# A change to a kernel

A Trainium2 kernel in raw Bass. Each change is traced through the code before it is run; then its result is given, and at the end why.

## The inputs

From the reference program:

~~~python
D_MODEL = 1024
BATCH = 1
SEQ = 2048
DEPTH = 1
D_MIX = D_MODEL
GLA_HEADS = 4
GLA_DV = 128
GLA_DK = 64
GLA_KEY = GLA_HEADS * GLA_DK
GLA_VAL = GLA_HEADS * GLA_DV
GATE_RANK = 16
GATE_TAU = 16.0
CHUNK = 64
CONV_CH = D_MIX - GLA_VAL
CONV_GROUPS = 8
CONV_W = 31
D_FF = 4 * D_MODEL
EPS = 1e-6
OFF_Q = 0
OFF_K = OFF_Q + GLA_KEY
OFF_V = OFF_K + GLA_KEY
OFF_G = OFF_V + GLA_VAL
OFF_A = OFF_G + GLA_VAL
OFF_C = OFF_A + GATE_RANK
D_IN = OFF_C + 2 * CONV_CH
kernel_name = "hybrid_gla_conformer_conv_block"
_drawn_inputs = setup_inputs
def setup_inputs(seed: int = 0) -> dict:
    key = jax.random.key(seed)
    ks = jax.random.split(key, 16)
    f32 = jnp.float32
    nrm = lambda k, shape, s: jax.random.normal(k, shape, f32) * s
    return {
        "x": jax.random.normal(ks[0], (BATCH, SEQ, D_MODEL), f32),
        "norm1_g": 1.0 + nrm(ks[1], (DEPTH, D_MODEL), 0.02),
        "w_in": nrm(ks[2], (DEPTH, D_MODEL, D_IN), D_MODEL ** -0.5),
        "w_gate_up": nrm(ks[3], (DEPTH, GATE_RANK, GLA_KEY), GATE_RANK ** -0.5),
        "b_gate": nrm(ks[4], (DEPTH, GLA_KEY), 0.1),
        "gla_norm_g": 1.0 + nrm(ks[5], (DEPTH, GLA_DV), 0.02),
        "conv_w": nrm(ks[6], (DEPTH, CONV_W, CONV_CH), CONV_W ** -0.5),
        "conv_b": nrm(ks[7], (DEPTH, CONV_CH), 0.02),
        "conv_norm_g": 1.0 + nrm(ks[8], (DEPTH, CONV_CH), 0.02),
        "conv_norm_b": nrm(ks[9], (DEPTH, CONV_CH), 0.02),
        "w_out": nrm(ks[10], (DEPTH, D_MIX, D_MODEL), D_MIX ** -0.5),
        "norm2_g": 1.0 + nrm(ks[11], (DEPTH, D_MODEL), 0.02),
        "w_mlp_in": nrm(ks[12], (DEPTH, D_MODEL, D_FF), D_MODEL ** -0.5),
        "w_mlp_out": nrm(ks[13], (DEPTH, D_FF, D_MODEL), D_FF ** -0.5),
        "final_norm_g": 1.0 + nrm(ks[14], (D_MODEL,), 0.02),
    }
def setup_inputs(seed=0):
    import zlib
    import numpy as np
    out = dict(_drawn_inputs(seed))
    spreads = {}
    factors = {'norm1_g': 2.837,
     'b_gate': 3.227,
     'gla_norm_g': 6.154,
     'conv_b': 12.181,
     'conv_norm_g': 46.253,
     'conv_norm_b': 46.171,
     'norm2_g': 9.822,
     'final_norm_g': 8.237}
    for name, (base, spread) in spreads.items():
        noise = np.random.default_rng([zlib.crc32(name.encode()), seed]).standard_normal(out[name].shape)
        drawn = base * np.exp(spread * noise) if base else spread * noise
        out[name] = __import__('jax').numpy.asarray(drawn.astype(out[name].dtype))
    for name, factor in factors.items():
        out[name] = (out[name] * factor).astype(out[name].dtype)
    return out
~~~

## The kernel

This version passes the check below. Parts that the changes do not touch are left out, as marked.

~~~python
from contextlib import ExitStack
import concourse.bass as bass
from concourse import mybir
F32 = mybir.dt.float32
F32R = mybir.dt.float32r
BF16 = mybir.dt.bfloat16
I32 = mybir.dt.int32
ALU = mybir.AluOpType
ACT = mybir.ActivationFunctionType
P = 128
D_MODEL = 1024
SEQ = 2048
HEADS = 4
DV = 128
DK = 64
KEY = HEADS * DK
VAL = HEADS * DV
RANK = 16
TAU = 16.0
CONV_CH = D_MODEL - VAL
CONV_GROUP = CONV_CH // 8
TAPS = 31
HALO = TAPS - 1
D_FF = 4 * D_MODEL
EPS = 1e-6
OFF_Q = 0
OFF_K = OFF_Q + KEY
OFF_V = OFF_K + KEY
OFF_G = OFF_V + VAL
OFF_A = OFF_G + VAL
OFF_C = OFF_A + RANK
KT = D_MODEL // P
BLK = 512
NB = SEQ // BLK
TT = BLK // P
CT = CONV_CH // P
PAIRS = HEADS // 2
LEVELS = [64, 32, 16, 8, 4, 2, 1]
NL = len(LEVELS)
NE = NL + 2
UNIT = 512
STAGES = 4
SLOTS = 4
CONV_UNITS = 2 * 2 * CT
FRONT_UNITS = CONV_UNITS + 2 * (KEY // P) * 2 + KT + 2 * HEADS
OUT_UNITS = 2 * KT
BLOCK_UNITS = FRONT_UNITS + OUT_UNITS
OUT_END = BLOCK_UNITS - CONV_UNITS
HALF = 1024
NH = SEQ // HALF
HT = HALF // P
FC = 256
FT = FC // P
NF = D_FF // FC
def three_products(nc, out, w_hi, w_lo, x_hi, x_lo, first, last):
    nc.tensor.matmul(out, w_hi, x_hi, start=first, stop=False)
    nc.tensor.matmul(out, w_hi, x_lo, start=False, stop=False)
    return nc.tensor.matmul(out, w_lo, x_hi, start=False, stop=last)
def block_steps(mix, nxt):
    before = (lambda *x: [x]) if mix else (lambda *x: [])
    unit = 0
    def take(name, arg, n):
        nonlocal unit
        unit += n
        return (name, arg, unit - n, n)
# ... lines 66 to 120 left out
    at = fill[0][2]
# ... lines 122 to 159 left out
EARLY_STEPS = 2
EARLY_TAPS = 16
ALL_TAPS = TAPS * CT
V_GLA = 13
GLA_SPAN = 8
GLA_SPAN_SHORT = 5.5
GN_UNITS = [0.5, 2, 3.6]
CN_UNITS = [2, 4, 5, 6, 7, 8, 9, 11, 13]
def mixer_block(nc, x, norm1_g, w_in, w_gate_up, b_gate, gla_norm_g, conv_w, conv_b,
                conv_norm_g, conv_norm_b, w_out, h_dram):
    with ExitStack() as ctx:
        def sb(name, shape, dt=F32):
            return ctx.enter_context(nc.sbuf_tensor(name, shape, dt))
        def sem(name):
            return ctx.enter_context(nc.semaphore(name))
# ... lines 175 to 228 left out
        acc = ctx.enter_context(nc.psum_tensor("acc", [P, 8, 512], F32))
# ... lines 230 to 278 left out
        FIRST = first_steps()
        START = block_steps(False, True)
        BODY = block_steps(True, True)
        END = block_steps(True, False)
        LAST = last_steps()
        def base(b):
            if isinstance(b, int) and b <= 0:
                return 0 if b < 0 else CONV_UNITS
            return b * BLOCK_UNITS if not (isinstance(b, int) and b == NB) else NB * BLOCK_UNITS - OUT_UNITS
        def run(eng, do):
            for s in FIRST:
                do(s, -1)
            for s in START:
                do(s, 0)
            with eng.Fori(1, NB - 1) as b:
                for s in BODY:
                    do(s, b)
            for s in END:
                do(s, NB - 1)
            for s in LAST:
                do(s, NB)
        LAST_UNIT = NB * BLOCK_UNITS
        assert all(n % STAGES == 0 for n in (CONV_UNITS, FRONT_UNITS, OUT_UNITS))
        LOWS = 2 * TT
        def first(b):
            return isinstance(b, int) and b <= 0
        def pair(step):
            return range(step[1] * 2, step[1] * 2 + 2)
# ... lines 307 to 309 left out
        h_t = h_dram.rearrange("(n p) d -> p n d", p=P)
# ... lines 311 to 323 left out
        STREAMS = [sources(steps) for steps in (FIRST, START, BODY, END, LAST)]
        assert [len(u) for u in STREAMS] == [CONV_UNITS, FRONT_UNITS, BLOCK_UNITS, OUT_END, OUT_UNITS]
        @block.sync
        def _(sp):
            def load(n, src, before):
                if before is not None:
                    sp.wait_ge(w_lo_ok, before)
                dst = w_raw[:, n % STAGES, :]
                if len(src.shape) == 3:
                    dst = dst.rearrange("p (k e) -> p k e", e=P)
                sp.dma_start(dst, src).then_inc(w_ld[n % STAGES], 16)
            def load_ahead(b, i):
                n = i + SLOTS + STAGES
# ... lines 337 to 344 left out
            def x_load(b, t):
                if not (isinstance(b, int) and b == 0 and t < 2):
                    sp.wait_ge(xt_pe, b * 2 * TT + 2 * (t - 1))
                if isinstance(b, int):
                    src = x_t[:, b * TT + t, :]
                else:
                    src = x_t[:, bass.ds(b * TT + t, 1), :].rearrange("p a d -> p (a d)")
                sp.dma_start(x_nat[:, t % 2, :], src).then_inc(x_ld[t % 2], 16)
            def tok(ap, b, half):
                if isinstance(b, int):
                    return ap[:, b * TT:b * TT + TT, half * 512:half * 512 + 512]
                return ap[:, bass.ds(b * TT, TT), half * 512:half * 512 + 512]
            def res_load(m, half):
                sp.wait_ge(h_st, (m * 2 + half + 1) * 16)
                if half == 0:
                    sp.wait_ge(x_ssq, NB * TT if isinstance(m, int) else (m + 3) * TT)
                sp.dma_start(res[:, :, :], tok(x_t, m, half)).then_inc(res_ld, 16)
            def h_store(m, half):
                sp.wait_ge(sum_ok, m * LOWS + (half + 1) * TT)
                sp.dma_start(tok(h_t, m, half), res[:, :, :]).then_inc(h_st, 16)
# ... lines 365 to 396 left out
            def mk(ins):
                n_made[0] += 1
                ins.then_inc(made, 1)
# ... lines 400 to 430 left out
            def split_lo(g, slot, stage):
                pool.wait_ge(w_hi_ok, g + 1)
                nc.gpsimd.tensor_tensor(w_lo[:, slot, :], w_raw[:, stage, :], w_hi[:, slot, :].bitcast(F32),
                                        ALU.subtract).then_inc(w_lo_ok, 1)
            def split_next(b, i):
                n = i + SLOTS
                if isinstance(b, int) and base(b) + n >= LAST_UNIT:
                    return
                split_lo(base(b) + n, n % SLOTS, n % STAGES)
# ... lines 440 to 505 left out
            def split_hi(g, slot, stage, b, n):
                act.wait_ge(w_ld[stage], (stage_round(b, n) + 1) * 16)
                if not (isinstance(g, int) and g < SLOTS):
                    act.wait_ge(w_used, g - SLOTS + 1)
                nc.scalar.activation(w_hi[:, slot, :], w_raw[:, stage, :], ACT.Copy).then_inc(w_hi_ok, 1)
            def stage_round(b, n):
                if isinstance(b, int):
                    return (base(b) + n) // STAGES
                return b * (BLOCK_UNITS // STAGES) + n // STAGES
            def split_next(b, i):
                n = i + SLOTS
                if isinstance(b, int) and base(b) + n >= LAST_UNIT:
                    return
                split_hi(base(b) + n, n % SLOTS, n % STAGES, b, n)
# ... lines 520 to 672 left out
            def carry_wait():
                nc.vector.tensor_copy(pace[:, :], one_col[:, :])
# ... lines 675 to 845 left out
            def weights(b, i):
                pe.wait_ge(w_lo_ok, base(b) + i + 1)
# ... lines 848 to 1031 left out
CONSTS = 16 * (1 + 1 + 2 + 4 + 1)
MADE = 12 + P // CONV_GROUP + 1 + 2 * NL
QK_BANK = [1, 1, 1, 0]
G_BANK = [1, 0, 1, 0]
X_BANKS = [(4, 5), (0, 1), (0, 1), (4, 5)]
OUT_BANK = [(4, 5, 0, 1), (0, 1, 4, 5)]
V_BANK = [1, 0, 4, 5]
GN_BANK = [2, 3, 6, 7]
CN_BANK = [4, 5, 4, 5]
def mlp_block(nc, h_dram, norm2_g, w_mlp_in, w_mlp_out, final_norm_g, out):
    with ExitStack() as ctx:
        def sb(name, shape, dt=F32):
            return ctx.enter_context(nc.sbuf_tensor(name, shape, dt))
        def sem(name):
            return ctx.enter_context(nc.semaphore(name))
        h_sb = sb("h_sb", [P, HT, D_MODEL])
        hn = sb("hn", [P, 2, D_MODEL])
        m_junk = sb("m_junk", [P, D_MODEL], BF16)
        g2_row = sb("g2_row", [P, D_MODEL])
        gf_row = sb("gf_row", [P, D_MODEL])
        m_ssq = sb("m_ssq", [P, HT])
        m_rstd = sb("m_rstd", [P, HT])
# ... lines 1054 to 1056 left out
        m_ident = sb("m_ident", [P, P])
        hT_hi = sb("hT_hi", [P, KT, HALF], F32R)
        hT_lo = sb("hT_lo", [P, KT, HALF], F32R)
        raw = sb("raw", [P, 2 * FT, D_MODEL])
        m_hi = sb("m_hi", [P, 2 * FT, D_MODEL], F32R)
        m_lo = sb("m_lo", [P, 2 * FT, D_MODEL], F32R)
        relu = sb("relu", [P, 2 * FT, 512])
        ff_hi = sb("ff_hi", [P, FT, HALF], F32R)
        ff_lo = sb("ff_lo", [P, FT, HALF], F32R)
        ps = ctx.enter_context(nc.psum_tensor("ps", [P, 8, 512], F32))
        rows_ld = sem("rows_ld")
        m_made = sem("m_made")
        h_ld = sem("h_ld")
        sq_ok = sem("sq_ok")
        rs_ok = sem("rs_ok")
        hn_ok = sem("hn_ok")
        m_ld = [sem(f"m_ld{i}") for i in range(2 * FT)]
        m_hi_ok = sem("m_hi_ok")
        m_lo_ok = sem("m_lo_ok")
        up_pe = sem("up_pe")
        relu_ok = sem("relu_ok")
        sqr_ok = sem("sqr_ok")
        ff_hi_ok = sem("ff_hi_ok")
        ff_lo_ok = sem("ff_lo_ok")
        down_pe = sem("down_pe")
        add_ok = sem("add_ok")
        fsq_ok = sem("fsq_ok")
        frs_ok = sem("frs_ok")
        fin_ok = sem("fin_ok")
        out_st = sem("out_st")
        block = ctx.enter_context(nc.Block())
        NG = HT * 2
        NT = HT * 2
        def up_n(half, f):
            return f * 4 + (half + 1) * NT
        def add_n(half, f):
            return f * NG + (half + 1) * NT
        h_t = h_dram.rearrange("(n p) d -> p n d", p=P)
        out_t = out.rearrange("(n p) d -> p n d", p=P)
        w1_t = w_mlp_in.rearrange("(k p) f -> p k f", p=P)
        w2_t = w_mlp_out.rearrange("(f p) d -> p f d", p=P)
        @block.sync
        def _(sp):
            sp.dma_start(g2_row[:, :], norm2_g.partition_broadcast(P)).then_inc(rows_ld, 16)
            sp.dma_start(gf_row[:, :], final_norm_g.partition_broadcast(P)).then_inc(rows_ld, 16)
            for half in range(NH):
                for t in range(HT):
                    if half > 0:
                        sp.wait_ge(out_st, (t + 1) * 16)
                    if t < 1:
                        pass
                    sp.dma_start(h_sb[:, t, :], h_t[:, half * HT + t, :]).then_inc(h_ld, 16)
                    sp.wait_ge(h_ld, (half * HT + t + 1) * 16)
                def step_weights(f):
                    for i in range(2 * FT):
                        if half > 0 or not isinstance(f, int):
                            sp.wait_ge(m_lo_ok, (f + half * NF - 1) * 2 * FT + i + 1)
                        if i < FT:
                            src = w1_t[:, :, bass.ds(f * FC + i * P, P)]
                            dst = raw[:, i, :].rearrange("p (k c) -> p k c", c=P)
                        else:
                            src = w2_t[:, bass.ds(f * FT + i - FT, 1), :].rearrange("p a d -> p (a d)")
                            dst = raw[:, i, :]
                        sp.dma_start(dst, src).then_inc(m_ld[i], 16)
                step_weights(0)
                with sp.Fori(1, NF) as f:
                    step_weights(f)
                for t in range(HT):
                    sp.wait_ge(fin_ok, half * HT + t + 1)
                    sp.dma_start(out_t[:, half * HT + t, :], h_sb[:, t, :]).then_inc(out_st, 16)
                    sp.wait_ge(out_st, (half * HT + t + 1) * 16)
        @block.gpsimd
        def _(pool):
            nc.gpsimd.memset(m_neg_half[:, :], -0.5)
            nc.gpsimd.memset(m_eps[:, :], EPS)
            nc.gpsimd.memset(m_inv_d[:, :], 1.0 / D_MODEL)
            nc.gpsimd.memset(m_ident[:, :], 0.0).then_inc(m_made, 1)
            pool.wait_ge(m_made, 1)
            nc.gpsimd.affine_select(out=m_ident[:, :], in_=m_ident[:, :], compare_op=ALU.not_equal, fill=1.0,
                                    base=0, pattern=[[-1, P]], channel_multiplier=1).then_inc(m_made, 1)
            def row_rstd(ready, done, n, t):
                pool.wait_ge(ready, n + 1)
                for i, (a, const, op) in enumerate(((m_ssq, m_inv_d, ALU.mult), (m_rstd, m_eps, ALU.add),
                                                    (m_rstd, m_neg_half, ALU.pow))):
                    if i > 0:
                        pool.wait_ge(done, 3 * n + i)
                    nc.gpsimd.tensor_tensor(m_rstd[:, t:t + 1], a[:, t:t + 1], const[:, :], op).then_inc(done, 1)
            for half in range(NH):
                for t in range(HT):
                    if half > 0:
                        pool.wait_ge(fin_ok, (half - 1) * HT + t + 1)
                    row_rstd(sq_ok, rs_ok, half * HT + t, t)
                with pool.Fori(half * NF, (half + 1) * NF) as f:
                    for i in range(2 * FT):
                        pool.wait_ge(m_hi_ok, f * 2 * FT + i + 1)
                        nc.gpsimd.tensor_tensor(m_lo[:, i, :], raw[:, i, :], m_hi[:, i, :].bitcast(F32),
                                                ALU.subtract).then_inc(m_lo_ok, 1)
                for t in range(HT):
                    pool.wait_ge(hn_ok, half * HT + t + 1)
                    row_rstd(fsq_ok, frs_ok, half * HT + t, t)
        @block.scalar
        def _(act):
            def split_hi(f, i):
                act.wait_ge(m_ld[i], (f + 1) * 16)
                nc.scalar.activation(m_hi[:, i, :], raw[:, i, :], ACT.Copy).then_inc(m_hi_ok, 1)
            def ff(half, f, i):
                act.wait_ge(up_pe, up_n(half, f) + i + 1)
                if i == 0:
                    act.wait_ge(add_ok, add_n(half, f))
                nc.scalar.activation(relu[:, i, :], ps[:, i, :], ACT.Relu).then_inc(relu_ok, 1)
            def ff_high(f, i):
                t, q = i // 2, i % 2
                act.wait_ge(sqr_ok, f * 4 + i + 1)
                nc.scalar.activation(ff_hi[:, t, q * 512:(q + 1) * 512], relu[:, i, :], ACT.Copy).then_inc(ff_hi_ok, 1)
            for half in range(NH):
                for t in range(HT):
                    n = half * HT + t
                    act.wait_ge(h_ld, (n + 1) * 16)
                    if n > 0:
                        act.wait_ge(sq_ok, n)
                    if half > 0:
                        act.wait_ge(fsq_ok, half * HT)
                        act.wait_ge(frs_ok, half * HT * 3)
                    nc.scalar.activation(m_junk[:, :], h_sb[:, t, :], ACT.Square,
                                         accum_out=m_ssq[:, t:t + 1]).then_inc(sq_ok, 1)
                    for g in range(2):
                        act.wait_ge(up_pe, half * NF * 4 + 2 * n + g + 1)
                        nc.scalar.activation(hT_hi[:, g * 4:g * 4 + 4, t * P:(t + 1) * P],
                                             ps[:, (2 * n + g) % 8, :].rearrange("p (k c) -> p k c", c=P),
                                             ACT.Copy).then_inc(relu_ok, 1)
                with act.Fori(half * NF, (half + 1) * NF) as f:
                    for i in range(FT):
                        act.wait_ge(up_pe, up_n(half, f))
                        split_hi(f, i)
                    act.wait_ge(add_ok, add_n(half, f))
                    for i in range(FT, 2 * FT):
                        split_hi(f, i)
                    for i in range(4):
                        ff(half, f, i)
                        ff_high(f, i)
                for t in range(HT):
                    n = half * HT + t
                    act.wait_ge(add_ok, add_n(half, (half + 1) * NF))
                    act.wait_ge(sq_ok, (half + 1) * HT)
                    act.wait_ge(rs_ok, (half + 1) * HT * 3)
                    if n > 0:
                        act.wait_ge(fsq_ok, n)
                    nc.scalar.activation(m_junk[:, :], h_sb[:, t, :], ACT.Square,
                                         accum_out=m_ssq[:, t:t + 1]).then_inc(fsq_ok, 1)
        @block.vector
        def _(dve):
            dve.wait_ge(rows_ld, 32)
            for half in range(NH):
                for t in range(HT):
                    n = half * HT + t
                    dve.wait_ge(rs_ok, 3 * (n + 1))
                    if n >= 2:
                        dve.wait_ge(up_pe, half * NF * 4 + 2 * (n - 1))
                    nc.vector.scalar_tensor_tensor(out=hn[:, t % 2, :], in0=h_sb[:, t, :], scalar=m_rstd[:, t:t + 1],
                                                   in1=g2_row[:, :], op0=ALU.mult, op1=ALU.mult).then_inc(hn_ok, 1)
                    for g in range(2):
                        dve.wait_ge(relu_ok, half * NF * 4 + 2 * n + g + 1)
                        at = (slice(None), slice(g * 4, g * 4 + 4), slice(t * P, (t + 1) * P))
                        nc.vector.tensor_tensor(hT_lo[at], ps[:, (2 * n + g) % 8, :].rearrange("p (k c) -> p k c", c=P),
                                                hT_hi[at].bitcast(F32), ALU.subtract).then_inc(add_ok, 1)
                with dve.Fori(half * NF, (half + 1) * NF) as f:
                    for i in range(4):
                        t, q = i // 2, i % 2
                        dve.wait_ge(relu_ok, up_n(half, f) + i + 1)
                        nc.vector.tensor_tensor(relu[:, i, :], relu[:, i, :], relu[:, i, :], ALU.mult).then_inc(sqr_ok, 1)
                        dve.wait_ge(ff_hi_ok, f * 4 + i + 1)
                        c = slice(q * 512, (q + 1) * 512)
                        nc.vector.tensor_tensor(ff_lo[:, t, c], relu[:, i, :], ff_hi[:, t, c].bitcast(F32),
                                                ALU.subtract).then_inc(ff_lo_ok, 1)
                    for n in range(NG):
                        t, c = n // 2, slice(n % 2 * 512, n % 2 * 512 + 512)
                        dve.wait_ge(down_pe, f * NG + n + 1)
                        nc.vector.tensor_tensor(h_sb[:, t, c], ps[:, 4 + n % 4, :], h_sb[:, t, c],
                                                ALU.add).then_inc(add_ok, 1)
                for t in range(HT):
                    n = half * HT + t
                    dve.wait_ge(frs_ok, 3 * (n + 1))
                    nc.vector.scalar_tensor_tensor(out=h_sb[:, t, :], in0=h_sb[:, t, :], scalar=m_rstd[:, t:t + 1],
                                                   in1=gf_row[:, :], op0=ALU.mult, op1=ALU.mult).then_inc(fin_ok, 1)
        @block.tensor
        def _(pe):
            pe.wait_ge(m_made, 2)
            for half in range(NH):
                for t in range(HT):
                    n = half * HT + t
                    pe.wait_ge(hn_ok, n + 1)
                    for g in range(2):
                        i = 2 * n + g
                        if half > 0 and t < 4:
                            pe.wait_ge(add_ok, add_n(half - 1, half * NF))
                        elif t >= 4:
                            pe.wait_ge(add_ok, half * NF * NG + i - 7)
                        for k in range(4):
                            kk = g * 4 + k
                            ins = nc.tensor.transpose(ps[:, i % 8, k * P:(k + 1) * P], hn[:, t % 2, kk * P:(kk + 1) * P],
                                                      m_ident[:, :])
                        ins.then_inc(up_pe, 1)
                pe.wait_ge(add_ok, add_n(half, half * NF))
                with pe.Fori(half * NF, (half + 1) * NF) as f:
                    for i in range(4):
                        t, q = i // 2, i % 2
                        if q == 0:
                            pe.wait_ge(m_lo_ok, f * 2 * FT + t + 1)
                        pe.wait_ge(relu_ok, up_n(half, f))
                        for k in range(KT):
                            c = slice(k * P, (k + 1) * P)
                            ins = three_products(nc, ps[:, i, :], m_hi[:, t, c], m_lo[:, t, c],
                                                 hT_hi[:, k, q * 512:(q + 1) * 512], hT_lo[:, k, q * 512:(q + 1) * 512],
                                                 k == 0, k == KT - 1)
                        ins.then_inc(up_pe, 1)
                    pe.wait_ge(m_lo_ok, (f + 1) * 2 * FT)
                    for n in range(NG):
                        t, q = n // 2, n % 2
                        c = slice(q * 512, (q + 1) * 512)
                        r = slice(t * P, (t + 1) * P)
                        if n == 0:
                            pe.wait_ge(ff_lo_ok, f * 4 + 3)
                        if n == NG // 2:
                            pe.wait_ge(ff_lo_ok, f * 4 + 4)
                        pe.wait_ge(add_ok, add_n(half, f) + max(n - 3, 0))
                        for i in range(FT):
                            o = ps[:, 4 + n % 4, :]
                            nc.tensor.matmul(o, ff_hi[:, i, r], m_hi[:, FT + i, c], start=(i == 0), stop=False)
                            nc.tensor.matmul(o, ff_hi[:, i, r], m_lo[:, FT + i, c], start=False, stop=False)
                            ins = nc.tensor.matmul(o, ff_lo[:, i, r], m_hi[:, FT + i, c], start=False, stop=(i == FT - 1))
                        ins.then_inc(down_pe, 1)
def hybrid_block(nc, x, norm1_g, w_in, w_gate_up, b_gate, gla_norm_g, conv_w, conv_b, conv_norm_g,
                 conv_norm_b, w_out, norm2_g, w_mlp_in, w_mlp_out, final_norm_g, out):
    h_dram = nc.dram_tensor("h_dram", [SEQ, D_MODEL], F32).ap()
    mixer_block(nc, x, norm1_g, w_in, w_gate_up, b_gate, gla_norm_g, conv_w, conv_b, conv_norm_g,
                conv_norm_b, w_out, h_dram)
    mlp_block(nc, h_dram, norm2_g, w_mlp_in, w_mlp_out, final_norm_g, out)
_INS = ["x", "norm1_g", "w_in", "w_gate_up", "b_gate", "gla_norm_g", "conv_w", "conv_b", "conv_norm_g",
        "conv_norm_b", "w_out", "norm2_g", "w_mlp_in", "w_mlp_out", "final_norm_g"]
_PER_CHANNEL = ["b_gate", "gla_norm_g", "conv_w", "conv_b", "conv_norm_g", "conv_norm_b"]
def kernel(**inputs):
# ... lines 1298 to 1302 left out
    for name in _INS:
# ... lines 1304 to 1310 left out
        args.append(nc.dram_tensor(f"in_{name}", a.shape, mybir.dt.from_np(a.dtype), kind="ExternalInput").ap())
    out = nc.dram_tensor("out_h", [SEQ, D_MODEL], F32, kind="ExternalOutput").ap()
# ... lines 1313 to 1316 left out
~~~

## The check

Each version is built for the chip and then run in the instruction-level simulator with its race detector on. The run must end, and the outputs must be finite and agree with the reference within bounds. A version can fail by a data race, a semaphore race, a deadlock, NaN or inf, wrong values, a read of memory that it has not written, or a refusal by the build. The simulator fills memory that was never written with NaN and refuses most reads of bytes that still belong to an earlier tile.

## Change 1, to the kernel above

~~~diff
--- before.py
+++ after.py
@@ -51,6 +51,7 @@
 HT = HALF // P
 FC = 256
 FT = FC // P
+HN = 2 * FT
 NF = D_FF // FC
 def three_products(nc, out, w_hi, w_lo, x_hi, x_lo, first, last):
     nc.tensor.matmul(out, w_hi, x_hi, start=first, stop=False)
@@ -160,7 +161,7 @@
 EARLY_STEPS = 2
 EARLY_TAPS = 16
 ALL_TAPS = TAPS * CT
-V_GLA = 13
+V_GLA = 16
 GLA_SPAN = 8
 GLA_SPAN_SHORT = 5.5
 GN_UNITS = [0.5, 2, 3.6]
@@ -1045,12 +1046,12 @@
         def sem(name):
             return ctx.enter_context(nc.semaphore(name))
         h_sb = sb("h_sb", [P, HT, D_MODEL])
-        hn = sb("hn", [P, 2, D_MODEL])
+        hn = sb("hn", [P, HN, D_MODEL])
         m_junk = sb("m_junk", [P, D_MODEL], BF16)
         g2_row = sb("g2_row", [P, D_MODEL])
         gf_row = sb("gf_row", [P, D_MODEL])
-        m_ssq = sb("m_ssq", [P, HT])
-        m_rstd = sb("m_rstd", [P, HT])
+        m_ssq = sb("m_ssq", [P, 2 * NH * HT])
+        m_rstd = sb("m_rstd", [P, 2 * NH * HT])
         m_neg_half = sb("m_neg_half", [P, 1])
         m_eps = sb("m_eps", [P, 1])
         m_inv_d = sb("m_inv_d", [P, 1])
@@ -1064,13 +1065,19 @@
         ff_hi = sb("ff_hi", [P, FT, HALF], F32R)
         ff_lo = sb("ff_lo", [P, FT, HALF], F32R)
         ps = ctx.enter_context(nc.psum_tensor("ps", [P, 8, 512], F32))
-        rows_ld = sem("rows_ld")
+        g2_ld = sem("g2_ld")
+        gf_ld = sem("gf_ld")
         m_made = sem("m_made")
-        h_ld = sem("h_ld")
+        hn_ld = [sem(f"hn_ld{i}") for i in range(HN)]
+        h_ld = [sem(f"h_ld{i}") for i in range(HT)]
+        out_st = [sem(f"out_st{i}") for i in range(HT)]
+        m_ld = [sem(f"m_ld{i}") for i in range(2 * FT)]
         sq_ok = sem("sq_ok")
         rs_ok = sem("rs_ok")
         hn_ok = sem("hn_ok")
-        m_ld = [sem(f"m_ld{i}") for i in range(2 * FT)]
+        tr_pe = sem("tr_pe")
+        tr_hi_ok = sem("tr_hi_ok")
+        tr_lo_ok = sem("tr_lo_ok")
         m_hi_ok = sem("m_hi_ok")
         m_lo_ok = sem("m_lo_ok")
         up_pe = sem("up_pe")
@@ -1080,51 +1087,77 @@
         ff_lo_ok = sem("ff_lo_ok")
         down_pe = sem("down_pe")
         add_ok = sem("add_ok")
-        fsq_ok = sem("fsq_ok")
-        frs_ok = sem("frs_ok")
         fin_ok = sem("fin_ok")
-        out_st = sem("out_st")
         block = ctx.enter_context(nc.Block())
         NG = HT * 2
-        NT = HT * 2
-        def up_n(half, f):
-            return f * 4 + (half + 1) * NT
-        def add_n(half, f):
-            return f * NG + (half + 1) * NT
+        UP = 2 * FT
+        def run(eng, begin, step):
+            begin()
+            for half in range(NH):
+                step(half * NF)
+                with eng.Fori(half * NF + 1, (half + 1) * NF - 1) as f:
+                    step(f)
+                step((half + 1) * NF - 1)
+        def wait(eng, sem_, count):
+            if not (isinstance(count, int) and count <= 0):
+                eng.wait_ge(sem_, count)
+        def is_step(f, n):
+            return isinstance(f, int) and f == n
         h_t = h_dram.rearrange("(n p) d -> p n d", p=P)
         out_t = out.rearrange("(n p) d -> p n d", p=P)
         w1_t = w_mlp_in.rearrange("(k p) f -> p k f", p=P)
         w2_t = w_mlp_out.rearrange("(f p) d -> p f d", p=P)
         @block.sync
         def _(sp):
-            sp.dma_start(g2_row[:, :], norm2_g.partition_broadcast(P)).then_inc(rows_ld, 16)
-            sp.dma_start(gf_row[:, :], final_norm_g.partition_broadcast(P)).then_inc(rows_ld, 16)
+            def hn_load(n):
+                if n >= HN:
+                    sp.wait_ge(tr_pe, 2 * (n - HN + 1))
+                sp.dma_start(hn[:, n % HN, :], h_t[:, n, :]).then_inc(hn_ld[n % HN], 16)
+            def h_load(half, t):
+                if half > 0:
+                    sp.wait_ge(out_st[t], half * 16)
+                sp.dma_start(h_sb[:, t, :], h_t[:, half * HT + t, :]).then_inc(h_ld[t], 16)
+            def out_store(half, t):
+                sp.wait_ge(fin_ok, half * HT + t + 1)
+                sp.dma_start(out_t[:, half * HT + t, :], h_sb[:, t, :]).then_inc(out_st[t], 16)
+            def weights(f, g):
+                for i in range(2 * FT):
+                    wait(sp, m_lo_ok, (f - 1) * 2 * FT + i + 1)
+                    if i < FT:
+                        src = w1_t[:, :, bass.ds(g * FC + i * P, P)]
+                        dst = raw[:, i, :].rearrange("p (k c) -> p k c", c=P)
+                    else:
+                        src = w2_t[:, bass.ds(g * FT + i - FT, 1), :].rearrange("p a d -> p (a d)")
+                        dst = raw[:, i, :]
+                    sp.dma_start(dst, src).then_inc(m_ld[i], 16)
+            sp.dma_start(hn[:, 0, :], h_t[:, 0, :]).then_inc(hn_ld[0], 16)
+            sp.dma_start(g2_row[:, :], norm2_g.partition_broadcast(P)).then_inc(g2_ld, 16)
+            for n in range(1, HN):
+                hn_load(n)
+            weights(0, 0)
+            for n in range(HN, HT):
+                hn_load(n)
+            for t in range(HT):
+                h_load(0, t)
+            sp.dma_start(gf_row[:, :], final_norm_g.partition_broadcast(P)).then_inc(gf_ld, 16)
             for half in range(NH):
-                for t in range(HT):
-                    if half > 0:
-                        sp.wait_ge(out_st, (t + 1) * 16)
-                    if t < 1:
-                        pass
-                    sp.dma_start(h_sb[:, t, :], h_t[:, half * HT + t, :]).then_inc(h_ld, 16)
-                    sp.wait_ge(h_ld, (half * HT + t + 1) * 16)
-                def step_weights(f):
-                    for i in range(2 * FT):
-                        if half > 0 or not isinstance(f, int):
-                            sp.wait_ge(m_lo_ok, (f + half * NF - 1) * 2 * FT + i + 1)
-                        if i < FT:
-                            src = w1_t[:, :, bass.ds(f * FC + i * P, P)]
-                            dst = raw[:, i, :].rearrange("p (k c) -> p k c", c=P)
-                        else:
-                            src = w2_t[:, bass.ds(f * FT + i - FT, 1), :].rearrange("p a d -> p (a d)")
-                            dst = raw[:, i, :]
-                        sp.dma_start(dst, src).then_inc(m_ld[i], 16)
-                step_weights(0)
-                with sp.Fori(1, NF) as f:
-                    step_weights(f)
-                for t in range(HT):
-                    sp.wait_ge(fin_ok, half * HT + t + 1)
-                    sp.dma_start(out_t[:, half * HT + t, :], h_sb[:, t, :]).then_inc(out_st, 16)
-                    sp.wait_ge(out_st, (half * HT + t + 1) * 16)
+                if half > 0:
+                    for t in range(HT):
+                        out_store(half - 1, t)
+                    for t in range(HT):
+                        h_load(half, t)
+                with sp.Fori(1, NF) as g:
+                    weights(g + half * NF, g)
+                if half + 1 < NH:
+                    for n in range((half + 1) * HT, (half + 1) * HT + HN):
+                        hn_load(n)
+                    weights((half + 1) * NF, 0)
+                    for n in range((half + 1) * HT + HN, (half + 2) * HT):
+                        hn_load(n)
+            for t in range(HT):
+                out_store(NH - 1, t)
+            for t in range(HT):
+                sp.wait_ge(out_st[t], NH * 16)
         @block.gpsimd
         def _(pool):
             nc.gpsimd.memset(m_neg_half[:, :], -0.5)
@@ -1134,157 +1167,213 @@
             pool.wait_ge(m_made, 1)
             nc.gpsimd.affine_select(out=m_ident[:, :], in_=m_ident[:, :], compare_op=ALU.not_equal, fill=1.0,
                                     base=0, pattern=[[-1, P]], channel_multiplier=1).then_inc(m_made, 1)
-            def row_rstd(ready, done, n, t):
-                pool.wait_ge(ready, n + 1)
+            def row_rstd(n):
+                pool.wait_ge(sq_ok, n + 1)
                 for i, (a, const, op) in enumerate(((m_ssq, m_inv_d, ALU.mult), (m_rstd, m_eps, ALU.add),
                                                     (m_rstd, m_neg_half, ALU.pow))):
                     if i > 0:
-                        pool.wait_ge(done, 3 * n + i)
-                    nc.gpsimd.tensor_tensor(m_rstd[:, t:t + 1], a[:, t:t + 1], const[:, :], op).then_inc(done, 1)
-            for half in range(NH):
-                for t in range(HT):
-                    if half > 0:
-                        pool.wait_ge(fin_ok, (half - 1) * HT + t + 1)
-                    row_rstd(sq_ok, rs_ok, half * HT + t, t)
-                with pool.Fori(half * NF, (half + 1) * NF) as f:
-                    for i in range(2 * FT):
-                        pool.wait_ge(m_hi_ok, f * 2 * FT + i + 1)
-                        nc.gpsimd.tensor_tensor(m_lo[:, i, :], raw[:, i, :], m_hi[:, i, :].bitcast(F32),
-                                                ALU.subtract).then_inc(m_lo_ok, 1)
-                for t in range(HT):
-                    pool.wait_ge(hn_ok, half * HT + t + 1)
-                    row_rstd(fsq_ok, frs_ok, half * HT + t, t)
+                        pool.wait_ge(rs_ok, 3 * n + i)
+                    nc.gpsimd.tensor_tensor(m_rstd[:, n:n + 1], a[:, n:n + 1], const[:, :], op).then_inc(rs_ok, 1)
+            def low(f, i):
+                pool.wait_ge(m_hi_ok, f * 2 * FT + i + 1)
+                nc.gpsimd.tensor_tensor(m_lo[:, i, :], raw[:, i, :], m_hi[:, i, :].bitcast(F32),
+                                        ALU.subtract).then_inc(m_lo_ok, 1)
+            def step(f):
+                for i in range(2 * FT):
+                    if not (is_step(f, NF) and i < FT):
+                        low(f, i)
+                if is_step(f, NF - 1):
+                    for n in range(HT, HT + HN):
+                        row_rstd(n)
+                    for i in range(FT):
+                        low(NF, i)
+                    for n in range(HT + HN, 2 * HT):
+                        row_rstd(n)
+                if is_step(f, NF) or is_step(f, 2 * NF - 1):
+                    for t in range(HT):
+                        row_rstd((2 if f == NF else 3) * HT + t)
+            def begin():
+                for n in range(HT):
+                    row_rstd(n)
+            run(pool, begin, step)
         @block.scalar
         def _(act):
+            def square(n):
+                act.wait_ge(hn_ld[n % HN], (n // HN + 1) * 16)
+                wait(act, sq_ok, n)
+                nc.scalar.activation(m_junk[:, :], hn[:, n % HN, :], ACT.Square,
+                                     accum_out=m_ssq[:, n:n + 1]).then_inc(sq_ok, 1)
+            def transposed_hi(n):
+                half, t = divmod(n, HT)
+                for g in range(2):
+                    i = 2 * n + g
+                    act.wait_ge(tr_pe, i + 1)
+                    nc.scalar.activation(hT_hi[:, g * 4:g * 4 + 4, t * P:(t + 1) * P],
+                                         ps[:, i % 4, :].rearrange("p (k c) -> p k c", c=P),
+                                         ACT.Copy).then_inc(tr_hi_ok, 1)
+            def last_square(half, t):
+                n = (half + 2) * HT + t
+                act.wait_ge(add_ok, ((half + 1) * NF - 1) * NG + 2 * t + 2)
+                act.wait_ge(sq_ok, n)
+                nc.scalar.activation(m_junk[:, :], h_sb[:, t, :], ACT.Square,
+                                     accum_out=m_ssq[:, n:n + 1]).then_inc(sq_ok, 1)
             def split_hi(f, i):
                 act.wait_ge(m_ld[i], (f + 1) * 16)
+                if i < FT:
+                    wait(act, up_pe, f * UP)
+                else:
+                    wait(act, down_pe, f * NG)
                 nc.scalar.activation(m_hi[:, i, :], raw[:, i, :], ACT.Copy).then_inc(m_hi_ok, 1)
-            def ff(half, f, i):
-                act.wait_ge(up_pe, up_n(half, f) + i + 1)
+            def ff(f, i):
+                act.wait_ge(up_pe, f * UP + i + 1)
                 if i == 0:
-                    act.wait_ge(add_ok, add_n(half, f))
+                    wait(act, ff_lo_ok, f * UP)
                 nc.scalar.activation(relu[:, i, :], ps[:, i, :], ACT.Relu).then_inc(relu_ok, 1)
-            def ff_high(f, i):
                 t, q = i // 2, i % 2
-                act.wait_ge(sqr_ok, f * 4 + i + 1)
+                act.wait_ge(sqr_ok, f * UP + i + 1)
                 nc.scalar.activation(ff_hi[:, t, q * 512:(q + 1) * 512], relu[:, i, :], ACT.Copy).then_inc(ff_hi_ok, 1)
-            for half in range(NH):
-                for t in range(HT):
-                    n = half * HT + t
-                    act.wait_ge(h_ld, (n + 1) * 16)
-                    if n > 0:
-                        act.wait_ge(sq_ok, n)
-                    if half > 0:
-                        act.wait_ge(fsq_ok, half * HT)
-                        act.wait_ge(frs_ok, half * HT * 3)
-                    nc.scalar.activation(m_junk[:, :], h_sb[:, t, :], ACT.Square,
-                                         accum_out=m_ssq[:, t:t + 1]).then_inc(sq_ok, 1)
-                    for g in range(2):
-                        act.wait_ge(up_pe, half * NF * 4 + 2 * n + g + 1)
-                        nc.scalar.activation(hT_hi[:, g * 4:g * 4 + 4, t * P:(t + 1) * P],
-                                             ps[:, (2 * n + g) % 8, :].rearrange("p (k c) -> p k c", c=P),
-                                             ACT.Copy).then_inc(relu_ok, 1)
-                with act.Fori(half * NF, (half + 1) * NF) as f:
+            def step(f):
+                for i in range(2 * FT):
+                    if not (is_step(f, NF) and i < FT):
+                        split_hi(f, i)
+                for i in range(UP):
+                    if is_step(f, NF - 1):
+                        square(HT + i)
+                    if is_step(f, NF):
+                        last_square(0, 2 * i)
+                        last_square(0, 2 * i + 1)
+                    ff(f, i)
+                if is_step(f, NF - 1):
                     for i in range(FT):
-                        act.wait_ge(up_pe, up_n(half, f))
-                        split_hi(f, i)
-                    act.wait_ge(add_ok, add_n(half, f))
-                    for i in range(FT, 2 * FT):
-                        split_hi(f, i)
-                    for i in range(4):
-                        ff(half, f, i)
-                        ff_high(f, i)
-                for t in range(HT):
-                    n = half * HT + t
-                    act.wait_ge(add_ok, add_n(half, (half + 1) * NF))
-                    act.wait_ge(sq_ok, (half + 1) * HT)
-                    act.wait_ge(rs_ok, (half + 1) * HT * 3)
-                    if n > 0:
-                        act.wait_ge(fsq_ok, n)
-                    nc.scalar.activation(m_junk[:, :], h_sb[:, t, :], ACT.Square,
-                                         accum_out=m_ssq[:, t:t + 1]).then_inc(fsq_ok, 1)
+                        split_hi(NF, i)
+                    for n in range(HT, 2 * HT):
+                        transposed_hi(n)
+                        if n + HN < 2 * HT:
+                            square(n + HN)
+                if is_step(f, 2 * NF - 1):
+                    for t in range(HT):
+                        last_square(1, t)
+            def begin():
+                for t in range(HT + 1):
+                    if t < HT:
+                        square(t)
+                    if t > 0:
+                        transposed_hi(t - 1)
+            run(act, begin, step)
         @block.vector
         def _(dve):
-            dve.wait_ge(rows_ld, 32)
-            for half in range(NH):
-                for t in range(HT):
-                    n = half * HT + t
-                    dve.wait_ge(rs_ok, 3 * (n + 1))
-                    if n >= 2:
-                        dve.wait_ge(up_pe, half * NF * 4 + 2 * (n - 1))
-                    nc.vector.scalar_tensor_tensor(out=hn[:, t % 2, :], in0=h_sb[:, t, :], scalar=m_rstd[:, t:t + 1],
-                                                   in1=g2_row[:, :], op0=ALU.mult, op1=ALU.mult).then_inc(hn_ok, 1)
-                    for g in range(2):
-                        dve.wait_ge(relu_ok, half * NF * 4 + 2 * n + g + 1)
-                        at = (slice(None), slice(g * 4, g * 4 + 4), slice(t * P, (t + 1) * P))
-                        nc.vector.tensor_tensor(hT_lo[at], ps[:, (2 * n + g) % 8, :].rearrange("p (k c) -> p k c", c=P),
-                                                hT_hi[at].bitcast(F32), ALU.subtract).then_inc(add_ok, 1)
-                with dve.Fori(half * NF, (half + 1) * NF) as f:
-                    for i in range(4):
-                        t, q = i // 2, i % 2
-                        dve.wait_ge(relu_ok, up_n(half, f) + i + 1)
-                        nc.vector.tensor_tensor(relu[:, i, :], relu[:, i, :], relu[:, i, :], ALU.mult).then_inc(sqr_ok, 1)
-                        dve.wait_ge(ff_hi_ok, f * 4 + i + 1)
-                        c = slice(q * 512, (q + 1) * 512)
-                        nc.vector.tensor_tensor(ff_lo[:, t, c], relu[:, i, :], ff_hi[:, t, c].bitcast(F32),
-                                                ALU.subtract).then_inc(ff_lo_ok, 1)
-                    for n in range(NG):
-                        t, c = n // 2, slice(n % 2 * 512, n % 2 * 512 + 512)
-                        dve.wait_ge(down_pe, f * NG + n + 1)
-                        nc.vector.tensor_tensor(h_sb[:, t, c], ps[:, 4 + n % 4, :], h_sb[:, t, c],
-                                                ALU.add).then_inc(add_ok, 1)
-                for t in range(HT):
-                    n = half * HT + t
-                    dve.wait_ge(frs_ok, 3 * (n + 1))
-                    nc.vector.scalar_tensor_tensor(out=h_sb[:, t, :], in0=h_sb[:, t, :], scalar=m_rstd[:, t:t + 1],
-                                                   in1=gf_row[:, :], op0=ALU.mult, op1=ALU.mult).then_inc(fin_ok, 1)
+            def normalise(n):
+                dve.wait_ge(rs_ok, 3 * (n + 1))
+                nc.vector.scalar_tensor_tensor(out=hn[:, n % HN, :], in0=hn[:, n % HN, :], scalar=m_rstd[:, n:n + 1],
+                                               in1=g2_row[:, :], op0=ALU.mult, op1=ALU.mult).then_inc(hn_ok, 1)
+            def transposed_lo(n):
+                half, t = divmod(n, HT)
+                for g in range(2):
+                    i = 2 * n + g
+                    dve.wait_ge(tr_hi_ok, i + 1)
+                    at = (slice(None), slice(g * 4, g * 4 + 4), slice(t * P, (t + 1) * P))
+                    nc.vector.tensor_tensor(hT_lo[at], ps[:, i % 4, :].rearrange("p (k c) -> p k c", c=P),
+                                            hT_hi[at].bitcast(F32), ALU.subtract).then_inc(tr_lo_ok, 1)
+            def last_norm(half, t):
+                n = (half + 2) * HT + t
+                dve.wait_ge(rs_ok, 3 * (n + 1))
+                nc.vector.scalar_tensor_tensor(out=h_sb[:, t, :], in0=h_sb[:, t, :], scalar=m_rstd[:, n:n + 1],
+                                               in1=gf_row[:, :], op0=ALU.mult, op1=ALU.mult).then_inc(fin_ok, 1)
+            def step(f):
+                for i in range(UP):
+                    if is_step(f, NF):
+                        last_norm(0, 2 * i)
+                        last_norm(0, 2 * i + 1)
+                    dve.wait_ge(relu_ok, f * UP + i + 1)
+                    nc.vector.tensor_tensor(relu[:, i, :], relu[:, i, :], relu[:, i, :], ALU.mult).then_inc(sqr_ok, 1)
+                    dve.wait_ge(ff_hi_ok, f * UP + i + 1)
+                    t, c = i // 2, slice(i % 2 * 512, i % 2 * 512 + 512)
+                    nc.vector.tensor_tensor(ff_lo[:, t, c], relu[:, i, :], ff_hi[:, t, c].bitcast(F32),
+                                            ALU.subtract).then_inc(ff_lo_ok, 1)
+                if is_step(f, NF - 1):
+                    for n in range(HT, HT + 2):
+                        normalise(n)
+                for n in range(NG):
+                    t, c = n // 2, slice(n % 2 * 512, n % 2 * 512 + 512)
+                    if n % 2 == 0 and isinstance(f, int) and f % NF == 0:
+                        dve.wait_ge(h_ld[t], (f // NF + 1) * 16)
+                    dve.wait_ge(down_pe, f * NG + n + 1)
+                    nc.vector.tensor_tensor(h_sb[:, t, c], ps[:, 4 + n % 4, :], h_sb[:, t, c],
+                                            ALU.add).then_inc(add_ok, 1)
+                    if n % 2 == 1 and is_step(f, NF - 1):
+                        transposed_lo(HT + t)
+                        if t + 2 < HT:
+                            normalise(HT + t + 2)
+                    if n % 2 == 1 and is_step(f, 2 * NF - 1) and t > 1:
+                        last_norm(1, t - 2)
+                if is_step(f, 2 * NF - 1):
+                    last_norm(1, HT - 2)
+                    last_norm(1, HT - 1)
+            def begin():
+                dve.wait_ge(g2_ld, 16)
+                for t in range(HT + 1):
+                    if t < HT:
+                        normalise(t)
+                    if t > 0:
+                        transposed_lo(t - 1)
+                dve.wait_ge(gf_ld, 16)
+            run(dve, begin, step)
         @block.tensor
         def _(pe):
-            pe.wait_ge(m_made, 2)
-            for half in range(NH):
-                for t in range(HT):
-                    n = half * HT + t
-                    pe.wait_ge(hn_ok, n + 1)
-                    for g in range(2):
-                        i = 2 * n + g
-                        if half > 0 and t < 4:
-                            pe.wait_ge(add_ok, add_n(half - 1, half * NF))
-                        elif t >= 4:
-                            pe.wait_ge(add_ok, half * NF * NG + i - 7)
-                        for k in range(4):
-                            kk = g * 4 + k
-                            ins = nc.tensor.transpose(ps[:, i % 8, k * P:(k + 1) * P], hn[:, t % 2, kk * P:(kk + 1) * P],
-                                                      m_ident[:, :])
-                        ins.then_inc(up_pe, 1)
-                pe.wait_ge(add_ok, add_n(half, half * NF))
-                with pe.Fori(half * NF, (half + 1) * NF) as f:
-                    for i in range(4):
-                        t, q = i // 2, i % 2
-                        if q == 0:
-                            pe.wait_ge(m_lo_ok, f * 2 * FT + t + 1)
-                        pe.wait_ge(relu_ok, up_n(half, f))
-                        for k in range(KT):
-                            c = slice(k * P, (k + 1) * P)
-                            ins = three_products(nc, ps[:, i, :], m_hi[:, t, c], m_lo[:, t, c],
-                                                 hT_hi[:, k, q * 512:(q + 1) * 512], hT_lo[:, k, q * 512:(q + 1) * 512],
-                                                 k == 0, k == KT - 1)
-                        ins.then_inc(up_pe, 1)
-                    pe.wait_ge(m_lo_ok, (f + 1) * 2 * FT)
-                    for n in range(NG):
-                        t, q = n // 2, n % 2
-                        c = slice(q * 512, (q + 1) * 512)
-                        r = slice(t * P, (t + 1) * P)
-                        if n == 0:
-                            pe.wait_ge(ff_lo_ok, f * 4 + 3)
-                        if n == NG // 2:
-                            pe.wait_ge(ff_lo_ok, f * 4 + 4)
-                        pe.wait_ge(add_ok, add_n(half, f) + max(n - 3, 0))
-                        for i in range(FT):
-                            o = ps[:, 4 + n % 4, :]
-                            nc.tensor.matmul(o, ff_hi[:, i, r], m_hi[:, FT + i, c], start=(i == 0), stop=False)
-                            nc.tensor.matmul(o, ff_hi[:, i, r], m_lo[:, FT + i, c], start=False, stop=False)
-                            ins = nc.tensor.matmul(o, ff_lo[:, i, r], m_hi[:, FT + i, c], start=False, stop=(i == FT - 1))
-                        ins.then_inc(down_pe, 1)
+            def transpose(n):
+                pe.wait_ge(hn_ok, n + 1)
+                for g in range(2):
+                    i = 2 * n + g
+                    if HT <= n < HT + 2:
+                        pe.wait_ge(relu_ok, NF * UP)
+                    elif i >= 4:
+                        pe.wait_ge(tr_lo_ok, i - 3)
+                    for k in range(4):
+                        kk = g * 4 + k
+                        ins = nc.tensor.transpose(ps[:, i % 4, k * P:(k + 1) * P], hn[:, n % HN, kk * P:(kk + 1) * P],
+                                                  m_ident[:, :])
+                    ins.then_inc(tr_pe, 1)
+            def up(f, i):
+                t, q = i // 2, i % 2
+                if q == 0:
+                    pe.wait_ge(m_lo_ok, f * 2 * FT + t + 1)
+                wait(pe, relu_ok, (f - 1) * UP + i + 1)
+                for k in range(KT):
+                    c = slice(k * P, (k + 1) * P)
+                    ins = three_products(nc, ps[:, i, :], m_hi[:, t, c], m_lo[:, t, c],
+                                         hT_hi[:, k, q * 512:(q + 1) * 512], hT_lo[:, k, q * 512:(q + 1) * 512],
+                                         k == 0, k == KT - 1)
+                ins.then_inc(up_pe, 1)
+            def down(f, n):
+                t, q = n // 2, n % 2
+                c = slice(q * 512, (q + 1) * 512)
+                r = slice(t * P, (t + 1) * P)
+                if n == 0:
+                    pe.wait_ge(ff_lo_ok, f * UP + 3)
+                if n == NG // 2:
+                    pe.wait_ge(ff_lo_ok, f * UP + 4)
+                wait(pe, add_ok, f * NG + n - 3)
+                for i in range(FT):
+                    o = ps[:, 4 + n % 4, :]
+                    nc.tensor.matmul(o, ff_hi[:, i, r], m_hi[:, FT + i, c], start=(i == 0), stop=False)
+                    nc.tensor.matmul(o, ff_hi[:, i, r], m_lo[:, FT + i, c], start=False, stop=False)
+                    ins = nc.tensor.matmul(o, ff_lo[:, i, r], m_hi[:, FT + i, c], start=False, stop=(i == FT - 1))
+                ins.then_inc(down_pe, 1)
+            def step(f):
+                if isinstance(f, int) and f % NF == 0:
+                    pe.wait_ge(tr_lo_ok, (f // NF + 1) * 2 * HT)
+                for i in range(UP):
+                    up(f, i)
+                pe.wait_ge(m_lo_ok, (f + 1) * 2 * FT)
+                for n in range(NG):
+                    down(f, n)
+                    if n % 2 == 1 and is_step(f, NF - 1):
+                        transpose(HT + n // 2)
+            def begin():
+                pe.wait_ge(m_made, 2)
+                for n in range(HT):
+                    transpose(n)
+            run(pe, begin, step)
 def hybrid_block(nc, x, norm1_g, w_in, w_gate_up, b_gate, gla_norm_g, conv_w, conv_b, conv_norm_g,
                  conv_norm_b, w_out, norm2_g, w_mlp_in, w_mlp_out, final_norm_g, out):
     h_dram = nc.dram_tensor("h_dram", [SEQ, D_MODEL], F32).ap()
~~~

### Trace

1. Hunks in order.
   - `HN = 2 * FT` = 4.
   - `V_GLA` 13 to 16 (mixer placement).
   - `hn` grows from 2 to `HN` rows; `m_ssq` and `m_rstd` get `2 * NH * HT` = 32 columns.
   - Semaphores: `rows_ld` splits into `g2_ld`, `gf_ld`; `h_ld`, `out_st` become 8 each; `hn_ld` (4), `tr_pe`, `tr_hi_ok`, `tr_lo_ok` are new; `fsq_ok`, `frs_ok` go.
   - Helpers `run`, `wait`, `is_step`; `NT`, `up_n`, `add_n` go.
   - Sync: `hn` is loaded separately from `h_sb`.
   - Pool, scalar, vector, tensor: loops become `begin`/`step`, half 1's norm and transposes run inside step 15, half 0's final norm inside step 16. Transposes now use banks `i % 4`.

2. `V_GLA`: its uses are not printed (block_steps and others are partly left out). No printed line shows a wait or bank that it breaks; it stays a residual risk.

3. Space. Per partition, KiB: h_sb 32, hn 16, m_junk 2, the two rows 8, hT pair 64, raw/m_hi/m_lo 48, relu 8, ff pair 16, ident 0.5, statistics 0.25. The total is about 195, while the Trainium skill's SBUF page gives about 208 usable on trn2. Printed semaphores number about 45 of the 256 on the core, of which some are reserved. Both fit.

4. Loop cover. NF = 16, NH = 2. `run` calls step 0, Fori 1..14, step 15, step 16, Fori 17..30, step 31. Sync's `Fori(1, NF)` gives weights 1..15 and 17..31, with 0 and 16 separate. A loop register makes `is_step` false, so special work happens once. No trip is lost or doubled.

5. `hn` slots. `hn_load(n)` waits `tr_pe >= 2 * (n - HN + 1)`: n=4 needs 2, n=8 needs 10, n=12 needs 18, n=15 needs 24. Each is the second transpose group of row n-4. Square reads come before `sq_ok`, then `rs_ok`, then `hn_ok`, then that transpose. Square(8) waits `hn_ld[0]` >= 48, its third load. Each slot has one DMA in flight, so no partial count from another DMA can meet the wait. In-place `normalise` follows the square through `rs_ok`.

6. `begin`. Act runs square 0, square 1, hi 0, square 2, hi 1. Vector runs norm 0, norm 1, lo 0, norm 2. Tensor needs `tr_lo_ok >= i - 3` at i=4, so lo of group 0, which precedes norm 2. Square(4) needs load 4, thus transpose 0, whose inputs are already made. `gf_ld` follows hn loads up to `tr_pe` 8 and unblocked h loads. It advances. Bank reuse: group i+4 waits for lo of i, and lo follows hi, so no two engines share a bank. Groups end at `tr_lo_ok` 16, and step 0 waits exactly `(0 + 1) * 2 * HT` = 16 before `up`.

7. Ordinary step, f=7. `split_hi` slots 0,1 wait `up_pe` 28 (up of step 6), slots 2,3 wait `down_pe` 112 (down of step 6). `low` follows through `m_hi_ok`, so m_lo has the same cover. Raw reloads wait `m_lo_ok` (f-1)*4+i+1. `up(7, i)` waits `relu_ok` 24+i+1, the relu read of that bank at step 6. `ff` waits `ff_lo_ok` 28, so relu rows are free. Are ff_hi/ff_lo still read by `down(6)`? Act passed `down_pe` 112 before `ff`, and vector gets it through `relu_ok`. Down row group n=0 needs i=0 and i=2: count 3; n=8 needs 4. Down n waits add n-4: `f * NG + n - 3`; at f=0 n=3 this is 0 and skipped, n=4 gives 1. Correct.

8. Does vector's h_sb accumulation have an own-engine read-after-write hole? Add (f,n) waits its down, which waited for add count 16f+n-3, above 16(f-1)+n+1. That orders the earlier add.

9. Step 15, deadlock question. Sync, after weights 15, issues hn 8..11 (`tr_pe` at most 16, already there), weights 16 (`m_lo_ok` 61..64), then hn 12..15. Act: split 15, then square 8..11 mixed with `ff`. Pool: low 15, rows 8..11, low(16,0), low(16,1), rows 12..15. Vector norms 8 and 9 before its adds; tensor does down 0,1, transpose 8.
   Act then does `split_hi(16,0..1)`: `m_ld` from weights 16, `up_pe` 64; both reachable. hi(8) needs `tr_pe` 17, after transpose 8; square(12) needs load 12, `tr_pe` 18, also transpose 8. Vector: adds 0,1, lo(8), norm(10), whose row came from square 10. Generally transpose(8+t) needs norm(8+t), made after lo(8+t-2); norm(8+t) for t>=4 needs square(8+t), after hi(8+t-4). Down(15,9) needs add 5 only (count 246). All arrows point back; there is no cycle.

10. Step 15 overwrites. Transposes 8, 9 use groups 16..19, banks 0..3, and wait `relu_ok` 64: every relu read of step 15 is complete. Group 20 waits `tr_lo_ok` 17, the lo of group 16. Downs and adds stay in banks 4..7. hT_hi is rewritten after act passed `up_pe` 64; hT_lo after `tr_hi_ok`, hence the same. On the tensor engine m_hi/m_lo slots 0,1 are read only by `up`, finished; `down(15)` uses slots 2,3. Step 16 skips i < FT in both pool and act, so `m_hi_ok` and `m_lo_ok` run 65,66 then 67,68 without a repeat.

11. Step 16. `split_hi(16,2)` waits `down_pe` 256, reached with step 15. Last squares wait `add_ok` 240+2t+2 and `sq_ok` 16+t; pool makes rows 16..23 after low(16,3). Vector's `last_norm(0,0)` waits `rs_ok` 51, reachable. Act `ff(16,0)` waits `sqr_ok` 65, after that norm, whose squares act issued earlier. Sync stores on `fin_ok` t+1, reloads on `out_st[t]` 16, and vector's first adds wait `h_ld[t]` 32. Weights 17 follow; they are not needed before step 17. Tensor waits `tr_lo_ok` 32, met by lo(15).

12. Step 31. Last square t waits `add_ok` 496+2t+2 and `sq_ok` 24+t. Vector runs `last_norm(1, t-2)` after adds of t, so its square's inputs exist. Remaining norms 6,7 follow. Stores wait `fin_ok` 9..16; final `out_st[t]` 32. `m_junk` rewrites each wait the previous square's `sq_ok`; since every row has its own m_ssq/m_rstd column, the removed `fsq_ok`/`frs_ok` reuse waits have nothing left to protect.

13. Values and operands. The up, down, transpose and norm formulas keep their operands; `normalise` reads h copied from the same `h_t` rows. In-place `scalar_tensor_tensor` uses SBUF operands all starting at partition 0. The DMAs keep 128 partitions and matching dtypes. `affine_select` and constants are unchanged, and `begin` of tensor keeps `m_made` 2.

14. Weighing: no printed count, bank or slot fails. The riskiest new access is half 1's transposes into banks 0..3 during step 15; `pe.wait_ge(relu_ok, NF * UP)` and then `tr_lo_ok` close it. The unseen effect of `V_GLA = 16` in the mixer is the main doubt. The forecast is a pass.

Verdict before the run: it passes the check (chance of passing: 81 in 100).

### Result

The version passed the check.

## Why change 1 passed

A near version deadlocked:

~~~text
DeadlockException: Deadlock detected!
simulate(): machine quiescent with 29 timeline(s) still parked — deadlock:
  core 0 I-10030: parked on SemWait { wait: SyncWait { sync_type: semaphore, id: 201, ant_name: Some("relu_ok"), wait_mode: sem_ge_imm, wait_value: Some(63), wait_reg: None }, receive_overhead_ns: 7 }
  core 0 I-11041: parked on SemWait { wait: SyncWait { sync_type: semaphore, id: 204, ant_name: Some("ff_lo_ok"), wait_mode: sem_ge_imm, wait_value: Some(63), wait_reg: None }, receive_overhead_ns: 12 }
[cut]
~~~

From that version to this one:

~~~diff
--- before.py
+++ after.py
@@ -52,5 +52,5 @@
 FC = 256
 FT = FC // P
-HN = 4
+HN = 2 * FT
 NF = D_FF // FC
 def three_products(nc, out, w_hi, w_lo, x_hi, x_lo, first, last):
@@ -1184,8 +1184,10 @@
                         low(f, i)
                 if is_step(f, NF - 1):
-                    for n in range(HT, 2 * HT):
+                    for n in range(HT, HT + HN):
                         row_rstd(n)
                     for i in range(FT):
                         low(NF, i)
+                    for n in range(HT + HN, 2 * HT):
+                        row_rstd(n)
                 if is_step(f, NF) or is_step(f, 2 * NF - 1):
                     for t in range(HT):
@@ -1237,6 +1239,5 @@
                 for i in range(UP):
                     if is_step(f, NF - 1):
-                        square(HT + 2 * i)
-                        square(HT + 2 * i + 1)
+                        square(HT + i)
                     if is_step(f, NF):
                         last_square(0, 2 * i)
@@ -1248,4 +1249,6 @@
                     for n in range(HT, 2 * HT):
                         transposed_hi(n)
+                        if n + HN < 2 * HT:
+                            square(n + HN)
                 if is_step(f, 2 * NF - 1):
                     for t in range(HT):
~~~

The weak place is the scalar engine's order in step 15. `square(12)` needs `hn_load(12)`, which waits `tr_pe` 2 * (12 - 4 + 1) = 18. That is transpose 8, which the tensor engine issues after `down(15, 1)`. `down(15, 0)` waits `ff_lo_ok` 15 * 4 + 3 = 63, so it needs `ff(15, 2)`.

The near version issued `square(HT + 2 * i)` and its partner before each `ff`. At i = 2 that puts `square(12)` in front of `ff(15, 2)` on the same in-order queue, so the cycle closes. The message fits. The wait on `relu_ok` 63 is the vector engine's for `ff(15, 2)`, and the wait on `ff_lo_ok` 63 is the tensor engine's for `down(15, 0)`. The printed part does not show the scalar wait, but the code leaves it on `hn_ld[0]` at 64.

Here `square(HT + i)` stops at row 11, whose load needs only `tr_pe` 16, met in `begin`. Rows 12 to 15 come from `square(n + HN)` after `transposed_hi(n)`, when transpose n has freed the slot. The deciding rule comes from the code: a wait may not stand ahead of the work that leads to its own increment.

The pool reorder looks unnecessary for this cycle, since nothing in step 15 waits on `low(16, i)`; not run alone.

On a chip. No chip run of this version is shown, and a pass in the simulator leaves that open.

The trace in hindsight. Step 9 decided it: it placed squares 8 to 11 among the `ff` calls with loads needing "at most 16", and `square(12)` after transpose 8, which is the order that the near version broke. It did not spell out that `down(15, 0)` waits on `ff(15, 2)`. Step 2 rested on left-out lines; the pass settles its doubt about `V_GLA = 16` for this check only. Step 14 named the transposes into banks 0 to 3 as riskiest, and the pass is consistent with its closing waits.

To carry over. When work for the next half is interleaved into the last step of a loop over a few recycled buffers, follow each early load back to the operation that frees its slot, and check that this operation needs nothing queued behind the load's reader on the same engine.
